# A change to a kernel

A Trainium2 kernel in Tile for eight cores. Each change is traced through the code before it is run; then its result is given, and at the end why.

## The inputs

From the reference program:

~~~python
D_MODEL = 1024
BATCH = 1
SEQ = 1024
DEPTH = 1
CTX_LEN = 256
GRID_W = 64
CHUNK = 2 * GRID_W
ROWS_PER_CHUNK = CHUNK // GRID_W
D_SSM = D_MODEL // 2
SSM_GROUP = 16
N_SSM_GROUPS = D_SSM // SSM_GROUP
SSM_STATE = 64
D_SGU = D_MODEL // 2
N_SGU_GROUPS = 8
SGU_GROUP = D_SGU // N_SGU_GROUPS
D_IN = 2 * D_SSM + 3 * D_SGU + 2 * D_MODEL
DEEPNORM_ALPHA = (2.0 * DEPTH) ** 0.25
DEEPNORM_BETA = (8.0 * DEPTH) ** -0.25
LN_EPS = 1e-6
DT_MIN = 1e-3
DT_MAX = 1e-1
kernel_name = 'hybrid_s5_sgu_parallel_gated_prefix_dit'
~~~

The reference program's inputs, by name, type and shape, before any split over the cores:

~~~text
x: bfloat16 [1, 1024, 1024]
c: bfloat16 [1, 1024]
ctx: bfloat16 [1, 256, 1024]
c_ctx: bfloat16 [1024]
w_mod: bfloat16 [1, 1024, 3072]
b_mod: bfloat16 [1, 3072]
w_in: bfloat16 [1, 1024, 4608]
b_in: bfloat16 [1, 4608]
ssm_lam_re: bfloat16 [1, 2, 32, 64]
ssm_lam_im: bfloat16 [1, 2, 32, 64]
ssm_log_dt: bfloat16 [1, 2, 32]
ssm_b_re: bfloat16 [1, 2, 32, 64, 16]
ssm_b_im: bfloat16 [1, 2, 32, 64, 16]
ssm_c_re: bfloat16 [1, 2, 32, 16, 64]
ssm_c_im: bfloat16 [1, 2, 32, 16, 64]
ssm_d: bfloat16 [1, 512]
glu_w: bfloat16 [1, 512, 512]
glu_b: bfloat16 [1, 512]
sgu_ln_g: bfloat16 [1, 512]
sgu_ln_b: bfloat16 [1, 512]
sgu_w: bfloat16 [1, 8, 128, 128]
sgu_b: bfloat16 [1, 8, 128]
w_branch_a: bfloat16 [1, 512, 1024]
w_branch_b: bfloat16 [1, 512, 1024]
w_out: bfloat16 [1, 1024, 1024]
b_out: bfloat16 [1, 1024]
ln_g: bfloat16 [1, 1024]
ln_b: bfloat16 [1, 1024]
~~~

## The kernel

This version passes the check below. Parts that the changes do not touch are left out, as marked.

~~~python
import math
from concourse import mybir
import concourse.bass as bass
import concourse.masks as masks
from concourse.replica_groups import get_cc_xor_peer_info
ALL = ("core_a", "core_b", "hbm")
ALPHA = 2.0 ** 0.25
EPS = 1e-6
MAGIC = 1.5 * 2.0 ** 23
TWO_PI = 6.283184
AF = mybir.ActivationFunctionType
OP = mybir.AluOpType
BF = mybir.dt.bfloat16
F32 = mybir.dt.float32
def input_shard_spec():
    return {
        "x": (None, ALL, None),
        "ctx": (None, ALL, None),
        "w_mod": (None, None, ALL),
        "b_mod": (None, ALL),
        "sgu_ln_g": (None, ALL),
        "sgu_ln_b": (None, ALL),
        "sgu_w": (None, ALL, None, None),
        "sgu_b": (None, ALL, None),
    }
def kernel(tc, ins, outs):
    nc = tc.nc
    V, S, P, T, SY = nc.vector, nc.scalar, nc.gpsimd, nc.tensor, nc.sync
    GRP = [list(range(8))]
    out = outs[0]
    with tc.sbuf_pool(name="sb", bufs=1) as sb, tc.psum_pool(name="ps", bufs=8) as pp:
        body(tc, ins, out, sb, pp)
def body(tc, ins, out, sb, pp):
    nc = tc.nc
    V, S, P, T, SY = nc.vector, nc.scalar, nc.gpsimd, nc.tensor, nc.sync
    GRP = [list(range(8))]
    cnt = [0]
    def t(shape, dt=BF):
        cnt[0] += 1
        return sb.tile(shape, dt, name=f"t{cnt[0]}")
    def ps():
        return pp.tile([128, 512], F32, name="bank")
    def psb():
        return pp.tile([128, 1024], BF, name="bank")
# ... lines 45 to 48 left out
    YB = t([128, 4, 128])
    ZG = t([128, 16, 128])
    GG = t([128, 4, 128])
    fin = t([128, 8, 1024])
    shared = [modAll[:], uR[:], hT[0][:], hT[1][:], stA[:], YB[:], ZG[:], GG[:], fin[:]]
    with tc.manual_schedule(), tc.collective(replica_groups=GRP, shared_outs=shared, sems=16) as cc:
        slots = list(cc.sems)
        def xchg(dst, src, **kw):
            recv = slots.pop()
            inc = cc.remote_dma_broadcast_einops(dst, src, remote_sem=recv, **kw)
            cc.wait_inc(recv, inc, acquire=[dst])
        x_sb = t([128, 1024])
        c_sb = t([32, 1024])
        c_nat = t([16, 128])
        wmod = t([128, 8, 384])
        bmod = t([1, 384])
        lam = t([8, 2, 2, 64]); ldt = t([128, 8])
        w_in = ins["w_in"][0].rearrange("(k p) n -> p k n", p=128)
        wu = t([128, 8, 512]); wz = t([128, 8, 512])
        B1 = t([128, 8, 16]); B2 = t([128, 8, 16])
        Cn = t([128, 192])
        rows = t([19, 128]); grow = t([8, 128]); borow = t([1, 1024])
        ogB = t([128, 1024]); obB = t([128, 1024])
        wv = t([128, 8, 192]); wg = t([128, 8, 256])
        bvrow = t([1, 192])
        sw_nat = t([128, 128])
        lng = t([128, 64]); lnb = t([128, 64])
        gluw = t([128, 4, 512])
        wo = t([128, 8, 1024])
        b_in = ins["b_in"][:, :]
        r8 = lambda a: a.rearrange("o (k p) -> (o k) p", p=128)
        dmy = t([1, 2], F32)
        V.memset(dmy[:], 0.0)
        wmv = ins["w_mod"][0].rearrange("(k p) n -> p k n", p=128)
        SY.dma_start(out=c_nat[0:8, :], in_=r8(ins["c"][:, :]))
        S.dma_start(out=c_nat[8:16, :], in_=ins["c_ctx"].rearrange("(k p) -> k p", p=128))
        SY.dma_start(out=wmod[:, 0:4], in_=wmv[:, 0:4])
        S.dma_start(out=c_sb[:], in_=ins["ctx"][0])
        S.dma_start(out=x_sb[:], in_=ins["x"][0])
        S.dma_start(out=wmod[:, 4:8], in_=wmv[:, 4:8])
        S.activation(dmy[:, 0:1], dmy[:, 1:2], AF.Tanh)
        pid = SY.partition_id()
        own = lambda key, sfx: ins[key].rearrange("o d (j s) %s -> (o d j) s %s" % (sfx, sfx), s=8)[:, bass.ds(pid, 1)]
        SY.dma_start(out=ldt[:], in_=own("ssm_log_dt", "").rearrange("q s -> s q").broadcast_to([128, 8]))
        for i, key in enumerate(("ssm_lam_re", "ssm_lam_im")):
            SY.dma_start(out=lam[:, i], in_=own(key, "p").broadcast_to([8, 2, 64]))
        SY.dma_start(out=bmod[:], in_=ins["b_mod"][:, :])
        SY.dma_start(out=B1[0:64], in_=own("ssm_b_re", "p c").rearrange("q s p c -> p (q s) c"))
        SY.dma_start(out=B1[64:128], in_=own("ssm_b_im", "p c").rearrange("q s p c -> p (q s) c"))
        SY.dma_start(out=Cn[:, 0:64], in_=own("ssm_c_re", "h p"))
        SY.dma_start(out=Cn[:, 64:128], in_=own("ssm_c_im", "h p"))
        SY.dma_start(out=rows[0:8, :], in_=r8(b_in[:, 0:1024]))
        idb = t([128, 128]); idf = t([128, 128], F32)
        masks.make_identity(nc, idf[:])
        warm = wz[:, 0, :]; V.memset(warm, 0.0)
        nhalf = t([128, 8], F32); V.memset(nhalf[:], -0.5)
        ones = t([1, 128]); V.memset(ones[:], 1.0)
        sg = t([128, 1], F32); nsg = t([128, 1], F32)
        V.memset(sg[0:64, :], -1.0); V.memset(sg[64:128, :], 1.0)
        V.memset(nsg[0:64, :], 1.0); V.memset(nsg[64:128, :], -1.0)
        halfpi = t([128, 1], F32); V.memset(halfpi[:], math.pi / 2)
        n2pi = t([128, 1], F32)
# ... lines 111 to 118 left out
        OO = [t([128, 4, 24, 16]) for _ in range(2)]
# ... lines 120 to 123 left out
        P.memset(OO[1][:, :, 17:24, :], 0.0)
        def dummies(n, src=None):
            pw = ps()
            for _ in range(n):
                if src is None:
                    T.matmul(pw[:], lhsT=wz[:, 0, 0:128], rhs=warm, start=True, stop=True)
                else:
                    T.matmul(pw[:, 0:384], lhsT=src[:, 0, 0:128], rhs=src[:, 0, :], start=True, stop=True)
        dummies(6)
        xh = t([128, 1024]); ysb = t([64, 16, 64]); ch = ysb[0:32].rearrange('p i c -> p (i c)'); cst = t([32, 4], F32)
        ct = t([16, 128], F32); cs = t([16, 128]); sc = t([128, 16])
        stx = t([128, 2, 6], F32); stc = t([32, 2, 6], F32); mvx = t([128, 2], F32); rx = t([128, 1], F32)
        dtb = t([128, 8], F32)
        S.activation(ct[:], c_nat[:], AF.Tanh, scale=0.5)
        V.bn_stats(stc[:, 0], c_sb[:, 0:512])
        V.scalar_tensor_tensor(ct[:], ct[:], 1.0, c_nat[:], OP.add, OP.mult)
        V.bn_stats(stc[:, 1], c_sb[:, 512:1024])
        V.tensor_scalar(cs[:], ct[:], 0.5, None, OP.mult)
        pc = psb()
        T.transpose(pc[:, 0:16], cs[:], idb[0:16, 0:16])
        V.bn_aggr(cst[:, 0:2], stc[:].rearrange("p a b -> p (a b)"))
        V.bn_stats(stx[:, 0], x_sb[:, 0:512])
        V.tensor_copy(sc[:], pc[:, 0:16])
        V.tensor_scalar(cst[:, 2:3], cst[:, 1:2], EPS, None, OP.add)
        V.bn_stats(stx[:, 1], x_sb[:, 512:1024])
        P.tensor_tensor(cst[:, 3:4], cst[:, 2:3], nhalf[0:32, 0:1], OP.pow)
        V.bn_aggr(mvx[:], stx[:].rearrange("p a b -> p (a b)"))
        V.tensor_scalar(ch, c_sb[:], cst[:, 0:1], cst[:, 3:4], OP.subtract, OP.mult)
        V.tensor_scalar(rx[:], mvx[:, 1:2], EPS, None, OP.add)
        P.tensor_tensor(rx[:], rx[:], nhalf[:, 0:1], OP.pow)
        S.activation(dtb[:], ldt[:], AF.Exp)
        pms = [ps() for _ in range(3)]
        for kh in range(2):
            for m in range(3):
                for k in range(4 * kh, 4 * kh + 4):
                    T.matmul(pms[m][:, 0:2], lhsT=wmod[:, k, m * 128:(m + 1) * 128], rhs=sc[:, k::8], start=(k == 0), stop=False)
        for m in range(3):
            T.matmul(pms[m][:, 0:2], lhsT=bmod[:, m * 128:(m + 1) * 128], rhs=ones[:, 0:2], start=False, stop=True)
        mod_s = t([128, 6], F32)
        for m in range(3):
            V.tensor_copy(mod_s[:, 2 * m:2 * m + 2], pms[m][:, 0:2])
        pz = ps()
        for i in range(2):
            T.matmul(pz[:, 8 * i:8 * i + 8], lhsT=lam[:, i].rearrange("q a p -> q (a p)"), rhs=idb[0:8, 0:8], start=True, stop=True)
        zT = t([128, 4, 8], F32)
        zr, psi, lr, li = (zT[:, j, :] for j in range(4))
        rr = t([128, 8], F32)
        sh17 = [128, 8, 17]
        pa = t(sh17, F32); pb = t(sh17, F32); ex = t(sh17, F32); mag = t(sh17, F32)
        sn = t(sh17, F32); co = t(sh17, F32)
        den = t([128, 8], F32); tmp = t([128, 8], F32); tm2 = t([128, 8], F32); nr = t([128, 8], F32)
        fr = t([128, 8], F32); fi = t([128, 8], F32)
        mt17 = Mt[:, 0:17].unsqueeze(1).broadcast_to(sh17)
        V.tensor_copy(zT[:, 2:4, :], pz[:, 0:16].rearrange("p (a b) -> p a b", a=2))
        V.tensor_tensor(zr, lr, dtb[:], OP.mult)
        V.scalar_tensor_tensor(psi, li, 1.0 / (2 * math.pi), dtb[:], OP.mult, OP.mult)
        V.tensor_tensor(ex[:], zr.unsqueeze(2).broadcast_to(sh17), mt17, OP.mult)
        S.activation(mag[:], ex[:], AF.Exp)
        V.tensor_scalar(rr[:], psi, MAGIC, MAGIC, OP.add, OP.subtract)
        V.tensor_scalar(xh[:], x_sb[:], mvx[:, 0:1], rx[:], OP.subtract, OP.mult)
        pxt = [psb(), psb()]; pct = psb()
        pB = ps(); pC = psb()
        for k in range(8):
            T.transpose(pct[:, k * 32:(k + 1) * 32], ch[:, k * 128:(k + 1) * 128], idb[0:32, 0:32])
        for k in range(8):
            T.transpose(pxt[k % 2][:, k // 2 * 128:k // 2 * 128 + 128], xh[:, k * 128:(k + 1) * 128], idb[:])
        xchg(modAll[:], mod_s[:], repeat="R p f -> S p R f")
        modv = modAll[:].rearrange("p r (m v) -> p (r m) v", v=2)
        for kh in range(2):
            P.tensor_copy(wu[:, 4 * kh, 0:1], mod_s[:, 0:1])
            SY.dma_start(out=wu[:, 4 * kh:4 * kh + 4], in_=w_in[:, 4 * kh:4 * kh + 4, 0:512])
        P.tensor_copy(wv[:, 0, 0:1], mod_s[:, 0:1])
        P.tensor_copy(wv[:, 0, 64:65], mod_s[:, 0:1])
        P.tensor_copy(wv[:, 0, 128:129], mod_s[:, 0:1])
        for j in range(3):
            SY.dma_start(out=wv[:, :, 64 * j:64 * j + 64], in_=w_in[:, :, bass.ds(pid * 64 + 1024 + 512 * j, 64)])
        SY.dma_start(out=wg[:], in_=w_in[:, :, bass.ds(pid * 256 + 2560, 256)])
        SY.dma_start(out=rows[15:19, :], in_=ins["ssm_d"][:, :].rearrange("o (j s c) -> (o j) s c", s=8, c=16)[:, bass.ds(pid, 1), :].broadcast_to([4, 8, 16]))
        SY.dma_start(out=rows[8:12, :], in_=r8(ins["glu_b"][:, :]))
        SY.dma_start(out=rows[12:14, :], in_=b_in[:, 2560:4608].rearrange("o (s j n) -> (o j) s n", s=8, j=2)[:, bass.ds(pid, 1), :])
        SY.dma_start(out=rows[14:15, :], in_=ins["sgu_b"][0])
        SY.dma_start(out=bvrow[:].rearrange("o (j n) -> o j n", j=3), in_=b_in[:, 1024:2560].rearrange("o (j n) -> o j n", j=3)[:, :, bass.ds(pid * 64, 64)])
        V.tensor_tensor(psi, psi, rr[:], OP.subtract)
        V.tensor_tensor(den[:], lr, lr, OP.mult)
        V.tensor_tensor(pa[:], psi.unsqueeze(2).broadcast_to(sh17), mt17, OP.mult)
        V.tensor_tensor(tmp[:], li, li, OP.mult)
        V.tensor_scalar(pb[:], pa[:], MAGIC, MAGIC, OP.add, OP.subtract)
        V.tensor_tensor(den[:], den[:], tmp[:], OP.add)
        V.tensor_tensor(pa[:], pa[:], pb[:], OP.subtract)
        V.reciprocal(den[:], den[:])
        sh80 = [128, 8, 80]
        fa = t(sh80, F32); fb = t(sh80, F32); dec = t(sh80, F32)
# ... lines 216 to 226 left out
        Pr = t(sh17, F32); Pi = t(sh17, F32)
        ar, ai = Pr[:, :, 1], Pi[:, :, 1]
        sc1 = t([128, 8, 2], F32)
        Q4 = t([128, 4, 8, 16], F32)
        hx = t([128, 8, 160])
        cx1 = t([128, 8, 32])
        vec = t([128, 8], F32); vech = t([128, 8], F32)
        CC = t([128, 2, 8, 16])
        V.tensor_scalar(B2[:].rearrange("p q c -> p (q c)"), pB[:, 0:128], sg[:], None, OP.mult)
        V.tensor_copy(vec[:], pC[:, 512:520])
        V.tensor_scalar(sc1[:], modv[:, 8:16, :], 1.0, None, OP.add)
        V.tensor_tensor(Pr[:], mag[:], co[:], OP.mult)
        V.tensor_tensor(Pi[:], mag[:], sn[:], OP.mult)
        V.tensor_tensor(cx1[:], pct[:, 0:256].rearrange("p (k t) -> p k t", k=8), sc1[:, :, 1:2].broadcast_to([128, 8, 32]), OP.mult)
        fsteps = [lambda: V.tensor_scalar(nr[:], ar, 1.0, None, OP.subtract),
                  lambda: V.tensor_tensor(tmp[:], ai, li, OP.mult),
                  lambda: V.tensor_tensor(fi[:], ai, lr, OP.mult),
                  lambda: V.tensor_tensor(fr[:], nr[:], lr, OP.mult),
                  lambda: V.tensor_tensor(tm2[:], nr[:], li, OP.mult),
                  lambda: V.tensor_tensor(fr[:], fr[:], tmp[:], OP.add),
                  lambda: V.tensor_tensor(fi[:], fi[:], tm2[:], OP.subtract),
                  lambda: V.tensor_tensor(fr[:], fr[:], den[:], OP.mult),
                  lambda: V.tensor_tensor(fi[:], fi[:], den[:], OP.mult)]
        hd = lambda k: (hx[:, k, 0:128], pxt[k % 2][:, k // 2 * 128:k // 2 * 128 + 128])
        for k in (1, 3, 5, 7):
            o, i_ = hd(k)
            S.activation(o, i_, AF.Identity, scale=sc1[:, k, 0:1], bias=modv[:, k, 0:1])
        for n, k in enumerate((0, 2, 4, 6)):
            o, i_ = hd(k)
            V.tensor_scalar(o, i_, sc1[:, k, 0:1], modv[:, k, 0:1], OP.mult, OP.add)
            if n == 0:
                V.tensor_tensor(hx[:, :, 128:160], cx1[:], modv[:, 0:8, 1:2].broadcast_to([128, 8, 32]), OP.add)
            for f_ in fsteps[2 * n:2 * n + 2]:
                f_()
        fsteps[8]()
        frb = fr[:].unsqueeze(2).broadcast_to([128, 8, 16]); fib = fi[:].unsqueeze(2).broadcast_to([128, 8, 16])
        Qr = t([128, 8, 16], F32); Qi = t([128, 8, 16], F32)
        V.tensor_tensor(Q4[:, 0], Pr[:, :, 0:16], frb, OP.mult)
        V.tensor_tensor(Q4[:, 1], Pi[:, :, 0:16], fib, OP.mult)
        V.tensor_tensor(Q4[:, 2], Pi[:, :, 0:16], frb, OP.mult)
        V.tensor_tensor(Qr[:], Q4[:, 0], Q4[:, 1], OP.subtract)
        V.tensor_tensor(Q4[:, 3], Pr[:, :, 0:16], fib, OP.mult)
        V.tensor_tensor(Qi[:], Q4[:, 2], Q4[:, 3], OP.add)
        V.tensor_scalar(vech, vec[:], 0.5, None, OP.mult)
        V.tensor_scalar(CC[:, 0].rearrange("p q h -> p (q h)"), pC[:, 0:128], nsg[:], None, OP.mult)
        V.tensor_scalar(CC[:, 1].rearrange("p q h -> p (q h)"), pC[:, 128:256], -1.0, None, OP.mult)
        GT = [t([128, 4, 16, 16]) for _ in range(2)]
        gx = t([128, 2, 2, 4, 17, 16]); gt2 = t([128, 4, 17, 16])
        def widen(ev, s_, cr, ci, n):
            sh = [128, 4, n, 16]
            for i, c_ in enumerate((cr, ci)):
                o, i_ = gx[:, s_, i, :, 0:n, :], c_.unsqueeze(3).broadcast_to(sh)
                if ev is S:
                    S.activation(o, i_, AF.Identity)
                else:
                    ev.tensor_copy(o, i_)
        def outer(s_, dst, w1, w2, n):
            sh = [128, 4, n, 16]
            V.tensor_tensor(dst, gx[:, s_, 0, :, 0:n, :], w1.unsqueeze(2).broadcast_to(sh), OP.mult)
            V.tensor_tensor(gt2[:, :, 0:n, :], gx[:, s_, 1, :, 0:n, :], w2.unsqueeze(2).broadcast_to(sh), OP.mult)
            V.tensor_tensor(dst, dst, gt2[:, :, 0:n, :], OP.add)
        qsl = [slice(0, 4), slice(4, 8)]
        rvG = [slice(15, None, -1), slice(0, 16)]
        rvO = [slice(0, 17), slice(16, None, -1)]
        ood = [OO[0][:, :, 7:24, :], OO[1][:, :, 0:17, :]]
        OF, OR = OO
        GL = t([128, 8, 2, 192])
# ... lines 294 to 313 left out
        SY.dma_start(out=wz[:], in_=w_in[:, :, 512:1024])
        SY.dma_start(out=sw_nat[:], in_=ins["sgu_w"][0, 0])
        SY.dma_start(out=lng[:], in_=ins["sgu_ln_g"][:, :].broadcast_to([128, 64]))
        SY.dma_start(out=lnb[:], in_=ins["sgu_ln_b"][:, :].broadcast_to([128, 64]))
        SY.dma_start(out=borow[:], in_=ins["b_out"][:, :])
        SY.dma_start(out=gluw[:], in_=ins["glu_w"][0].rearrange("(j p) n -> p j n", p=128))
        SY.dma_start(out=ogB[:], in_=ins["ln_g"][:, :].broadcast_to([128, 1024]))
        SY.dma_start(out=obB[:], in_=ins["ln_b"][:, :].broadcast_to([128, 1024]))
# ... lines 322 to 325 left out
        P.memset(dec[:, :, 0:1], 0.0)
        def relayout(g, ev):
            pr_ = ps()
            for i in range(8):
                T.matmul(pr_[:, 0:160], lhsT=sel[:, 112 - 16 * i:240 - 16 * i], rhs=uRv[:, :, g, i, :], start=(i == 0), stop=(i == 7))
            pv_ = pr_[:, 0:160].rearrange("p (r n) -> p r n", n=20)
            dsts = ((ut[:, g, :, 16:80], 0, 16, 8), (ut[:, g, :, 0:16], 16, 20, 2), (ut[:, g, :, 80:96], 16, 20, 2))
            for dst, lo, hi, n in dsts:
                o, i_ = dst.rearrange("p a (r n) -> p a r n", n=n), pv_[:, :, lo:hi].rearrange("p r (a n) -> p a r n", a=2)
                if ev is V:
                    V.tensor_copy(o, i_)
                else:
                    S.activation(o, i_, AF.Identity)
        def glt(d):
            pg = psb()
            for g in range(4):
                for a in range(2):
                    s_ = (g * 2 + a) * 128
                    T.transpose(pg[:, s_:s_ + 128], GT[d][:, g, 8 * a:8 * a + 8, :].rearrange("p i c -> p (i c)"), idb[:])
            pgv = pg[:].rearrange("p (g a s) -> p g a s", g=4, a=2)
            S.activation(GL[:, qsl[d], :, 0:128], pgv, AF.Identity)
            S.activation(GL[:, qsl[d], :, 128:192], pgv[:, :, :, 0:64], AF.Identity)
        widen(S, 1, Qr[:, qsl[1], rvG[1]], Qi[:, qsl[1], rvG[1]], 16)
        outer(0, GT[0][:], B1[:, qsl[0], :], B2[:, qsl[0], :], 16)
        outer(1, GT[1][:], B1[:, qsl[1], :], B2[:, qsl[1], :], 16)
        widen(P, 0, Pr[:, qsl[0], rvO[0]], Pi[:, qsl[0], rvO[0]], 17)
        widen(P, 1, Pr[:, qsl[1], rvO[1]], Pi[:, qsl[1], rvO[1]], 17)
        dummies(8, wmod)
        relayout(0, V); relayout(1, V); relayout(2, S); relayout(3, V)
        glt(0)
        S.activation(fb[:], fa[:], AF.Abs)
        S.activation(rotn[:], fa[:], AF.Sin, scale=n2pi[:])
        S.activation(cosT[:], fb[:], AF.Sin, scale=-TWO_PI, bias=halfpi[:])
        wst = t(sh80); wt2 = t(sh80); hp = t(sh80)
        HH = [t([128, 4, 64]) for _ in range(2)]
        h1 = wt2[:, :, 0:64]; h2 = t([128, 8, 64])
        pvs = [None, None]
        def states(d):
            pvs[d] = [ps(), ps()]
            for w_, off in ((0, 0), (1, 64)):
                for g in range(4):
                    for a in range(2):
                        rhs = ut[:, g, a, 0:80] if d == 0 else ut[:, g, a, 95:15:-1]
                        T.matmul(pvs[d][w_][:, 80 * g:80 * g + 80], lhsT=GL[:, 4 * d + g, a, off:off + 128], rhs=rhs, start=(a == 0), stop=(a == 1))
# ... lines 370 to 380 left out
        def sgu_in(kp):
            pw = ps()
            for k2 in range(2):
                tk = 2 * kp + k2
                o = pw[:, 192 * k2:192 * k2 + 192]
                for k in range(8):
                    T.matmul(o, lhsT=hT[k // 4][:, tk, k % 4, :], rhs=wv[:, k, :], start=(k == 0), stop=False)
                T.matmul(o, lhsT=ones[:, 0:128], rhs=bvrow[:], start=False, stop=True)
            return pw
        def sgu_act(kp, pw):
            pv = pw[:, 0:384].rearrange("p (k n) -> p k n", k=2)
            ks = slice(2 * kp, 2 * kp + 2)
            S.activation(guv[:, ks, :], pv[:, :, 0:128], AF.Gelu_apprx_tanh)
            S.activation(tz[:, ks, :], pv[:, :, 128:192], AF.Tanh, scale=0.5)
        def sgu_dve(kp, pw):
            pv = pw[:, 0:384].rearrange("p (k n) -> p k n", k=2)
            ks = slice(2 * kp, 2 * kp + 2)
            for k2 in range(2):
                V.bn_stats(st[:, 2 * kp + k2, :], guv[:, 2 * kp + k2, 64:128])
            V.scalar_tensor_tensor(uz[:, ks, :], tz[:, ks, :], 1.0, pv[:, :, 128:192], OP.add, OP.mult)
        def gates(j, hf):
            pg = ps()
            for k in range(8):
                T.matmul(pg[:], lhsT=wg[:, k, 128 * j:128 * j + 128], rhs=hT[k // 4][:, 4 * hf:4 * hf + 4, k % 4, :], start=(k == 0), stop=(k == 7))
            S.activation(tg[:, j, 512 * hf:512 * hf + 512], pg[:], AF.Tanh, scale=0.5, bias=vech2[:, 12 + j:13 + j])
        KK = t([128, 4, 3, 128])
        TT = t([16, 4, 240])
        g4 = lambda a: a.rearrange("p (g n) -> p g n", g=4)
        states(0)
        S.activation(dmy[:, 0:1], dmy[:, 1:2], AF.Gelu_apprx_tanh)
        glt(1)
        pw0 = sgu_in(0)
        states(1)
        fl = lambda a: a.rearrange("p a b -> p (a b)")
        outer(0, ood[0], CC[:, 0, qsl[0], :], CC[:, 1, qsl[0], :], 17)
        outer(1, ood[1], CC[:, 0, qsl[1], :], CC[:, 1, qsl[1], :], 17)
        for d in range(2):
            qs = qsl[d]
            pvw = [pvs[d][w_][:, 0:320].rearrange("p (g n) -> p g n", g=4) for w_ in range(2)]
            V.tensor_tensor(wst[:, qs], pvw[0], cosT[:, qs], OP.mult)
            V.tensor_tensor(wt2[:, qs], pvw[1], rotn[:, qs], OP.mult)
            V.tensor_tensor(wst[:, qs], wst[:, qs], wt2[:, qs], OP.add)
            V.tensor_tensor_scan(fl(hp[:, qs]), fl(dec[:, qs]), fl(wst[:, qs]), 0.0, OP.mult, OP.add)
            P.tensor_tensor(h1[:, qs], hp[:, qs, 15:79], cosT[:, qs, 15:79], OP.mult)
# ... lines 425 to 438 left out
        for g in range(4):
            T.matmul(pk1[:, 128 * g:128 * g + 128], lhsT=GT[0][:, g, 8:16, :], rhs=OF[:, g, 8:16, :], start=True, stop=True)
        S.activation(KK[:, :, 2, :], g4(pk1[:]), AF.Identity)
        pk2 = ps()
        for i in range(8):
            T.matmul(pk2[:], lhsT=sel[:, 112 - 16 * i:240 - 16 * i], rhs=TT[:, :, 112 - 16 * i:240 - 16 * i], start=(i == 0), stop=(i == 7))
        S.activation(KK[:, :, 1, :], g4(pk2[:]), AF.Identity)
        sgu_act(0, pw0)
        pw1 = sgu_in(1)
        sgu_act(1, pw1)
        pw2 = sgu_in(2)
        sgu_act(2, pw2)
        for d in range(2):
            ph_ = ps()
            qs = qsl[d]
            T.matmul(ph_[:, 0:256], lhsT=perm[:], rhs=hp[:, qs, 15:79], start=True, stop=True)
            V.tensor_tensor(h2[:, qs], ph_[:, 0:256].rearrange("p (g n) -> p g n", g=4), rotn[:, qs, 15:79], OP.mult)
            V.tensor_tensor(HH[d][:] if d == 0 else HH[d][:, :, ::-1], h1[:, qs], h2[:, qs], OP.subtract)
        sgu_dve(0, pw0)
        sgu_dve(1, pw1)
        pw3 = sgu_in(3)
        swT = t([128, 128])
        g_sb = t([64, 1024])
        gv = g_sb[:].rearrange("p (n a i) -> p a i n", a=2, i=8)
        for gp in range(2):
            py = ps()
            for g2 in range(2):
                g = gp * 2 + g2
# ... lines 467 to 484 left out
                T.transpose(pyt[0:64, 64 * i:64 * i + 64], ysb[:, 8 * a + i, :], idb[0:64, 0:64])
            S.activation(gv[:, a], pyt[0:64, 0:512].rearrange("p (i n) -> p i n", i=8), AF.Gelu_apprx_tanh)
        xchg(GG[:], g_sb[:], rearrange="R (j c) (S t) -> S (R c) j t", sizes=dict(c=16, S=8))
        sgu_dve(2, pw2)
        sgu_act(3, pw3)
        sgu_dve(3, pw3)
        xchg(stA[:], st[:].rearrange("p k s -> p (k s)"), repeat="R p f -> S p R f")
        S.activation(swT[:], pq[:, 0:128], AF.Identity)
        V.tensor_copy(grow[:], pgt[0:8, 0:128])
        wov = ins["w_out"][0].rearrange("(k p) n -> p k n", p=128)
        tz2 = t([128, 4, 128]); sz = t([128, 4, 128])
        pz2 = [ps(), ps()]
        for j in range(4):
            pj = pz2[j % 2][:, 128 * (j // 2):128 * (j // 2) + 128]
# ... lines 499 to 506 left out
        for q in range(4):
            SY.dma_start(out=wo[:, 2 * q:2 * q + 2], in_=wov[:, 2 * q:2 * q + 2])
        V.scalar_tensor_tensor(sz[:], tz2[:], 1.0, sz[:], OP.add, OP.mult)
        V.tensor_tensor(uz[:], uz[:], guv[:, :, 0:64], OP.mult)
        gates(0, 0)
        sel8 = t([8, 8, 128])
        P.tensor_copy(sel8[:], idb[0:8, 0:8].unsqueeze(2).broadcast_to([8, 8, 128]))
        stv = stA[:].rearrange("p r (k s) -> p k r s", s=6)
        mvv = t([128, 8, 2], F32)
# ... lines 516 to 529 left out
        for k in range(8):
            V.tensor_scalar(vn[:, k, :], guv[:, k, 64:128], mvv[:, k, 0:1], rv[:, k:k + 1], OP.subtract, OP.mult)
        V.tensor_tensor(vn[:], vn[:], lng[:].unsqueeze(1).broadcast_to([128, 8, 64]), OP.mult)
        V.tensor_tensor(vn[:], vn[:], lnb[:].unsqueeze(1).broadcast_to([128, 8, 64]), OP.add)
        gates(0, 1)
        pvm = ps()
        T.matmul(pvm[:], lhsT=swT[:], rhs=vn[:], start=True, stop=True)
        yb = t([128, 8, 64])
        V.scalar_tensor_tensor(yb[:].rearrange("p k c -> p (k c)"), pvm[:], vec2[:, 14:15], uz[:].rearrange("p k c -> p (k c)"), OP.add, OP.mult)
        for jo in range(4):
            V.scalar_tensor_tensor(ya[:, jo, :], th[:, jo, :], 1.0, ya[:, jo, :], OP.add, OP.mult)
        gB = t([128, 1024], F32)
        for hf in range(2):
# ... lines 543 to 549 left out
        ybT = xh[0:64, :]
        V.tensor_copy(ybT, pyb[0:64, :])
        xchg(YB[:], ybT, rearrange="R (j c) (S t) -> S (R c) j t", sizes=dict(c=16, S=8))
        gates(1, 0); gates(1, 1)
        xchg(ZG[:], tg[:], rearrange="R p e (S t) -> S p (R e) t", sizes=dict(S=8))
        m4 = hx[:, :, 0:128]; ma = guv
        r4 = lambda a: a.rearrange("p (r t) -> p r t", r=4)
        pas, pbs = [], []
        for hf in range(2):
            pa_ = ps(); pas.append(pa_)
            for r in range(4):
                for j in range(4):
                    T.matmul(pa_[:, 128 * r:128 * r + 128], lhsT=wa[:, j, 512 * hf + 128 * r:512 * hf + 128 * r + 128], rhs=ya[:, j, :], start=(j == 0), stop=(j == 3))
        for hf in range(2):
# ... lines 564 to 567 left out
        for hf in range(2):
            hs = slice(4 * hf, 4 * hf + 4)
            V.scalar_tensor_tensor(ma[:, hs, :], ZG[:, hs, :], 1.0, r4(pas[hf][:]), OP.add, OP.mult)
            V.scalar_tensor_tensor(m4[:, hs, :], ZG[:, 8 + 4 * hf:12 + 4 * hf, :], 1.0, r4(pbs[hf][:]), OP.add, OP.mult)
            V.tensor_tensor(m4[:, hs, :], m4[:, hs, :], ma[:, hs, :], OP.add)
        z = t([128, 1024], F32)
        st2 = t([128, 2, 6], F32)
        four = t([1, 128]); V.memset(four[:], 4.0)
        pos = [ps(), ps()]
        for hf in range(2):
            sl = slice(512 * hf, 512 * hf + 512)
            T.matmul(pos[hf][:], lhsT=four[:], rhs=borow[:, sl], start=True, stop=False)
            for k in range(8):
                T.matmul(pos[hf][:], lhsT=m4[:, k, :], rhs=wo[:, k, sl], start=False, stop=(k == 7))
        for hf in range(2):
            sl = slice(512 * hf, 512 * hf + 512)
            V.tensor_tensor(gB[:, sl], pos[hf][:], gB[:, sl], OP.mult)
            V.scalar_tensor_tensor(z[:, sl], x_sb[:, sl], ALPHA, gB[:, sl], OP.mult, OP.add)
            V.bn_stats(st2[:, hf], z[:, sl])
        mvz = t([128, 2], F32); rz = t([128, 1], F32)
        V.bn_aggr(mvz[:], st2[:].rearrange("p a b -> p (a b)"))
        V.tensor_scalar(rz[:], mvz[:, 1:2], EPS, None, OP.add)
        P.tensor_tensor(rz[:], rz[:], nhalf[:, 0:1], OP.pow)
        o_sb = xh
        for hf in range(2):
            sl = slice(512 * hf, 512 * hf + 512)
            V.scalar_tensor_tensor(z[:, sl], z[:, sl], mvz[:, 0:1], ogB[:, sl], OP.subtract, OP.mult)
        for hf in range(2):
            sl = slice(512 * hf, 512 * hf + 512)
            V.scalar_tensor_tensor(o_sb[:, sl], z[:, sl], rz[:], obB[:, sl], OP.mult, OP.add)
        fslots = [slots.pop() for _ in range(8)]
        for arm in tc.SwitchCoreId([mybir.EngineType.Pool], n=128):
            me = arm.logical % 8
            p = get_cc_xor_peer_info(arm.logical, me)
            cc.remote_dma(fin[:, me, :], o_sb[:], remote_sem=fslots[me], pid=p.peer_pid, routing_id=p.peer_routing_id, dma_engine_mask=p.peer_dma_mask)
            if me == 0:
                for x_ in range(8):
                    q = get_cc_xor_peer_info(arm.logical, x_)
                    cc.wait_inc(fslots[x_], bin(q.peer_dma_mask).count("1"), acquire=[fin[:, x_, :]])
        with tc.If(nc.partition_id() == 0):
            for r in range(8):
                (SY if r % 2 == 0 else S).dma_start(out=out[0, 128 * r:128 * r + 128, :], in_=fin[:, r, :])
~~~

## The check

Each version is built for the chip and then run in the instruction-level simulator with its race detector on. The run must end, and the outputs must be finite and agree with the reference within bounds. A version can fail by a data race, a semaphore race, a deadlock, NaN or inf, wrong values, a read of memory that it has not written, or a refusal by the build. The simulator fills memory that was never written with NaN and refuses most reads of bytes that still belong to an earlier tile. Tile gives a tile its slot at its first write; tiles of one tag take their slots in the order in which the code first writes them, while other ready work may be reordered; a deadlock over slots is found when the kernel is built.

## Change 1, to the kernel above

~~~diff
--- before.py
+++ after.py
@@ -51,7 +51,7 @@
     GG = t([128, 4, 128])
     fin = t([128, 8, 1024])
     shared = [modAll[:], uR[:], hT[0][:], hT[1][:], stA[:], YB[:], ZG[:], GG[:], fin[:]]
-    with tc.manual_schedule(), tc.collective(replica_groups=GRP, shared_outs=shared, sems=16) as cc:
+    with tc.manual_schedule(), tc.collective(replica_groups=GRP, shared_outs=shared, sems=24) as cc:
         slots = list(cc.sems)
         def xchg(dst, src, **kw):
             recv = slots.pop()
@@ -70,7 +70,7 @@
         rows = t([19, 128]); grow = t([8, 128]); borow = t([1, 1024])
         ogB = t([128, 1024]); obB = t([128, 1024])
         wv = t([128, 8, 192]); wg = t([128, 8, 256])
-        bvrow = t([1, 192])
+        bvrow = t([128, 192])
         sw_nat = t([128, 128])
         lng = t([128, 64]); lnb = t([128, 64])
         gluw = t([128, 4, 512])
@@ -93,6 +93,7 @@
         for i, key in enumerate(("ssm_lam_re", "ssm_lam_im")):
             SY.dma_start(out=lam[:, i], in_=own(key, "p").broadcast_to([8, 2, 64]))
         SY.dma_start(out=bmod[:], in_=ins["b_mod"][:, :])
+        SY.dma_start(out=wu[:, 0:4], in_=w_in[:, 0:4, 0:512])
         SY.dma_start(out=B1[0:64], in_=own("ssm_b_re", "p c").rearrange("q s p c -> p (q s) c"))
         SY.dma_start(out=B1[64:128], in_=own("ssm_b_im", "p c").rearrange("q s p c -> p (q s) c"))
         SY.dma_start(out=Cn[:, 0:64], in_=own("ssm_c_re", "h p"))
@@ -103,6 +104,9 @@
         warm = wz[:, 0, :]; V.memset(warm, 0.0)
         nhalf = t([128, 8], F32); V.memset(nhalf[:], -0.5)
         ones = t([1, 128]); V.memset(ones[:], 1.0)
+        four = t([1, 128]); V.memset(four[:], 4.0)
+        row0 = t([128, 128]); P.memset(row0[:], 0.0); P.memset(row0[0:1, :], 1.0)
+        P.memset(bvrow[:], 0.0)
         sg = t([128, 1], F32); nsg = t([128, 1], F32)
         V.memset(sg[0:64, :], -1.0); V.memset(sg[64:128, :], 1.0)
         V.memset(nsg[0:64, :], 1.0); V.memset(nsg[64:128, :], -1.0)
@@ -135,23 +139,23 @@
         stx = t([128, 2, 6], F32); stc = t([32, 2, 6], F32); mvx = t([128, 2], F32); rx = t([128, 1], F32)
         dtb = t([128, 8], F32)
         S.activation(ct[:], c_nat[:], AF.Tanh, scale=0.5)
+        V.scalar_tensor_tensor(ct[:], ct[:], 1.0, c_nat[:], OP.add, OP.mult)
         V.bn_stats(stc[:, 0], c_sb[:, 0:512])
-        V.scalar_tensor_tensor(ct[:], ct[:], 1.0, c_nat[:], OP.add, OP.mult)
-        V.bn_stats(stc[:, 1], c_sb[:, 512:1024])
         V.tensor_scalar(cs[:], ct[:], 0.5, None, OP.mult)
         pc = psb()
         T.transpose(pc[:, 0:16], cs[:], idb[0:16, 0:16])
+        V.bn_stats(stc[:, 1], c_sb[:, 512:1024])
+        V.tensor_copy(sc[:], pc[:, 0:16])
         V.bn_aggr(cst[:, 0:2], stc[:].rearrange("p a b -> p (a b)"))
         V.bn_stats(stx[:, 0], x_sb[:, 0:512])
-        V.tensor_copy(sc[:], pc[:, 0:16])
         V.tensor_scalar(cst[:, 2:3], cst[:, 1:2], EPS, None, OP.add)
+        P.tensor_tensor(cst[:, 3:4], cst[:, 2:3], nhalf[0:32, 0:1], OP.pow)
         V.bn_stats(stx[:, 1], x_sb[:, 512:1024])
-        P.tensor_tensor(cst[:, 3:4], cst[:, 2:3], nhalf[0:32, 0:1], OP.pow)
         V.bn_aggr(mvx[:], stx[:].rearrange("p a b -> p (a b)"))
-        V.tensor_scalar(ch, c_sb[:], cst[:, 0:1], cst[:, 3:4], OP.subtract, OP.mult)
         V.tensor_scalar(rx[:], mvx[:, 1:2], EPS, None, OP.add)
         P.tensor_tensor(rx[:], rx[:], nhalf[:, 0:1], OP.pow)
         S.activation(dtb[:], ldt[:], AF.Exp)
+        V.tensor_scalar(ch, c_sb[:], cst[:, 0:1], cst[:, 3:4], OP.subtract, OP.mult)
         pms = [ps() for _ in range(3)]
         for kh in range(2):
             for m in range(3):
@@ -161,7 +165,7 @@
             T.matmul(pms[m][:, 0:2], lhsT=bmod[:, m * 128:(m + 1) * 128], rhs=ones[:, 0:2], start=False, stop=True)
         mod_s = t([128, 6], F32)
         for m in range(3):
-            V.tensor_copy(mod_s[:, 2 * m:2 * m + 2], pms[m][:, 0:2])
+            S.activation(mod_s[:, 2 * m:2 * m + 2], pms[m][:, 0:2], AF.Identity)
         pz = ps()
         for i in range(2):
             T.matmul(pz[:, 8 * i:8 * i + 8], lhsT=lam[:, i].rearrange("q a p -> q (a p)"), rhs=idb[0:8, 0:8], start=True, stop=True)
@@ -180,6 +184,7 @@
         V.tensor_tensor(ex[:], zr.unsqueeze(2).broadcast_to(sh17), mt17, OP.mult)
         S.activation(mag[:], ex[:], AF.Exp)
         V.tensor_scalar(rr[:], psi, MAGIC, MAGIC, OP.add, OP.subtract)
+        V.tensor_tensor(psi, psi, rr[:], OP.subtract)
         V.tensor_scalar(xh[:], x_sb[:], mvx[:, 0:1], rx[:], OP.subtract, OP.mult)
         pxt = [psb(), psb()]; pct = psb()
         pB = ps(); pC = psb()
@@ -189,9 +194,8 @@
             T.transpose(pxt[k % 2][:, k // 2 * 128:k // 2 * 128 + 128], xh[:, k * 128:(k + 1) * 128], idb[:])
         xchg(modAll[:], mod_s[:], repeat="R p f -> S p R f")
         modv = modAll[:].rearrange("p r (m v) -> p (r m) v", v=2)
-        for kh in range(2):
-            P.tensor_copy(wu[:, 4 * kh, 0:1], mod_s[:, 0:1])
-            SY.dma_start(out=wu[:, 4 * kh:4 * kh + 4], in_=w_in[:, 4 * kh:4 * kh + 4, 0:512])
+        P.tensor_copy(wu[:, 4, 0:1], mod_s[:, 0:1])
+        SY.dma_start(out=wu[:, 4:8], in_=w_in[:, 4:8, 0:512])
         P.tensor_copy(wv[:, 0, 0:1], mod_s[:, 0:1])
         P.tensor_copy(wv[:, 0, 64:65], mod_s[:, 0:1])
         P.tensor_copy(wv[:, 0, 128:129], mod_s[:, 0:1])
@@ -202,10 +206,9 @@
         SY.dma_start(out=rows[8:12, :], in_=r8(ins["glu_b"][:, :]))
         SY.dma_start(out=rows[12:14, :], in_=b_in[:, 2560:4608].rearrange("o (s j n) -> (o j) s n", s=8, j=2)[:, bass.ds(pid, 1), :])
         SY.dma_start(out=rows[14:15, :], in_=ins["sgu_b"][0])
-        SY.dma_start(out=bvrow[:].rearrange("o (j n) -> o j n", j=3), in_=b_in[:, 1024:2560].rearrange("o (j n) -> o j n", j=3)[:, :, bass.ds(pid * 64, 64)])
-        V.tensor_tensor(psi, psi, rr[:], OP.subtract)
+        SY.dma_start(out=bvrow[0:1].rearrange("o (j n) -> o j n", j=3), in_=b_in[:, 1024:2560].rearrange("o (j n) -> o j n", j=3)[:, :, bass.ds(pid * 64, 64)])
+        V.tensor_tensor(pa[:], psi.unsqueeze(2).broadcast_to(sh17), mt17, OP.mult)
         V.tensor_tensor(den[:], lr, lr, OP.mult)
-        V.tensor_tensor(pa[:], psi.unsqueeze(2).broadcast_to(sh17), mt17, OP.mult)
         V.tensor_tensor(tmp[:], li, li, OP.mult)
         V.tensor_scalar(pb[:], pa[:], MAGIC, MAGIC, OP.add, OP.subtract)
         V.tensor_tensor(den[:], den[:], tmp[:], OP.add)
@@ -232,33 +235,33 @@
         cx1 = t([128, 8, 32])
         vec = t([128, 8], F32); vech = t([128, 8], F32)
         CC = t([128, 2, 8, 16])
-        V.tensor_scalar(B2[:].rearrange("p q c -> p (q c)"), pB[:, 0:128], sg[:], None, OP.mult)
-        V.tensor_copy(vec[:], pC[:, 512:520])
+        S.activation(B2[:].rearrange("p q c -> p (q c)"), pB[:, 0:128], AF.Identity, scale=sg[:])
+        S.activation(vec[:], pC[:, 512:520], AF.Identity)
+        S.activation(CC[:, 0].rearrange("p q h -> p (q h)"), pC[:, 0:128], AF.Identity, scale=nsg[:])
+        S.activation(CC[:, 1].rearrange("p q h -> p (q h)"), pC[:, 128:256], AF.Identity, scale=-1.0)
+        S.activation(vech[:], pC[:, 512:520], AF.Identity, scale=0.5)
+        hd = lambda k: (hx[:, k, 0:128], pxt[k % 2][:, k // 2 * 128:k // 2 * 128 + 128])
         V.tensor_scalar(sc1[:], modv[:, 8:16, :], 1.0, None, OP.add)
-        V.tensor_tensor(Pr[:], mag[:], co[:], OP.mult)
-        V.tensor_tensor(Pi[:], mag[:], sn[:], OP.mult)
-        V.tensor_tensor(cx1[:], pct[:, 0:256].rearrange("p (k t) -> p k t", k=8), sc1[:, :, 1:2].broadcast_to([128, 8, 32]), OP.mult)
-        fsteps = [lambda: V.tensor_scalar(nr[:], ar, 1.0, None, OP.subtract),
-                  lambda: V.tensor_tensor(tmp[:], ai, li, OP.mult),
-                  lambda: V.tensor_tensor(fi[:], ai, lr, OP.mult),
-                  lambda: V.tensor_tensor(fr[:], nr[:], lr, OP.mult),
-                  lambda: V.tensor_tensor(tm2[:], nr[:], li, OP.mult),
-                  lambda: V.tensor_tensor(fr[:], fr[:], tmp[:], OP.add),
-                  lambda: V.tensor_tensor(fi[:], fi[:], tm2[:], OP.subtract),
-                  lambda: V.tensor_tensor(fr[:], fr[:], den[:], OP.mult),
-                  lambda: V.tensor_tensor(fi[:], fi[:], den[:], OP.mult)]
-        hd = lambda k: (hx[:, k, 0:128], pxt[k % 2][:, k // 2 * 128:k // 2 * 128 + 128])
-        for k in (1, 3, 5, 7):
+        for k in (1, 3, 5):
             o, i_ = hd(k)
             S.activation(o, i_, AF.Identity, scale=sc1[:, k, 0:1], bias=modv[:, k, 0:1])
-        for n, k in enumerate((0, 2, 4, 6)):
+        V.tensor_tensor(cx1[:], pct[:, 0:256].rearrange("p (k t) -> p k t", k=8), sc1[:, :, 1:2].broadcast_to([128, 8, 32]), OP.mult)
+        for n, k in enumerate((0, 2, 4, 6, 7)):
             o, i_ = hd(k)
             V.tensor_scalar(o, i_, sc1[:, k, 0:1], modv[:, k, 0:1], OP.mult, OP.add)
             if n == 0:
                 V.tensor_tensor(hx[:, :, 128:160], cx1[:], modv[:, 0:8, 1:2].broadcast_to([128, 8, 32]), OP.add)
-            for f_ in fsteps[2 * n:2 * n + 2]:
-                f_()
-        fsteps[8]()
+        V.tensor_tensor(Pr[:], mag[:], co[:], OP.mult)
+        V.tensor_tensor(Pi[:], mag[:], sn[:], OP.mult)
+        V.tensor_scalar(nr[:], ar, 1.0, None, OP.subtract)
+        V.tensor_tensor(tmp[:], ai, li, OP.mult)
+        V.tensor_tensor(fi[:], ai, lr, OP.mult)
+        V.tensor_tensor(fr[:], nr[:], lr, OP.mult)
+        V.tensor_tensor(tm2[:], nr[:], li, OP.mult)
+        V.tensor_tensor(fr[:], fr[:], tmp[:], OP.add)
+        V.tensor_tensor(fi[:], fi[:], tm2[:], OP.subtract)
+        V.tensor_tensor(fr[:], fr[:], den[:], OP.mult)
+        V.tensor_tensor(fi[:], fi[:], den[:], OP.mult)
         frb = fr[:].unsqueeze(2).broadcast_to([128, 8, 16]); fib = fi[:].unsqueeze(2).broadcast_to([128, 8, 16])
         Qr = t([128, 8, 16], F32); Qi = t([128, 8, 16], F32)
         V.tensor_tensor(Q4[:, 0], Pr[:, :, 0:16], frb, OP.mult)
@@ -267,9 +270,6 @@
         V.tensor_tensor(Qr[:], Q4[:, 0], Q4[:, 1], OP.subtract)
         V.tensor_tensor(Q4[:, 3], Pr[:, :, 0:16], fib, OP.mult)
         V.tensor_tensor(Qi[:], Q4[:, 2], Q4[:, 3], OP.add)
-        V.tensor_scalar(vech, vec[:], 0.5, None, OP.mult)
-        V.tensor_scalar(CC[:, 0].rearrange("p q h -> p (q h)"), pC[:, 0:128], nsg[:], None, OP.mult)
-        V.tensor_scalar(CC[:, 1].rearrange("p q h -> p (q h)"), pC[:, 128:256], -1.0, None, OP.mult)
         GT = [t([128, 4, 16, 16]) for _ in range(2)]
         gx = t([128, 2, 2, 4, 17, 16]); gt2 = t([128, 4, 17, 16])
         def widen(ev, s_, cr, ci, n):
@@ -347,12 +347,15 @@
             S.activation(GL[:, qsl[d], :, 128:192], pgv[:, :, :, 0:64], AF.Identity)
         widen(S, 1, Qr[:, qsl[1], rvG[1]], Qi[:, qsl[1], rvG[1]], 16)
         outer(0, GT[0][:], B1[:, qsl[0], :], B2[:, qsl[0], :], 16)
+        widen(P, 0, Pr[:, qsl[0], rvO[0]], Pi[:, qsl[0], rvO[0]], 17)
         outer(1, GT[1][:], B1[:, qsl[1], :], B2[:, qsl[1], :], 16)
-        widen(P, 0, Pr[:, qsl[0], rvO[0]], Pi[:, qsl[0], rvO[0]], 17)
         widen(P, 1, Pr[:, qsl[1], rvO[1]], Pi[:, qsl[1], rvO[1]], 17)
+        outer(0, ood[0], CC[:, 0, qsl[0], :], CC[:, 1, qsl[0], :], 17)
+        outer(1, ood[1], CC[:, 0, qsl[1], :], CC[:, 1, qsl[1], :], 17)
         dummies(8, wmod)
-        relayout(0, V); relayout(1, V); relayout(2, S); relayout(3, V)
+        relayout(0, S); relayout(1, S); relayout(2, S); relayout(3, S)
         glt(0)
+        dummies(6, wmod)
         S.activation(fb[:], fa[:], AF.Abs)
         S.activation(rotn[:], fa[:], AF.Sin, scale=n2pi[:])
         S.activation(cosT[:], fb[:], AF.Sin, scale=-TWO_PI, bias=halfpi[:])
@@ -385,7 +388,7 @@
                 o = pw[:, 192 * k2:192 * k2 + 192]
                 for k in range(8):
                     T.matmul(o, lhsT=hT[k // 4][:, tk, k % 4, :], rhs=wv[:, k, :], start=(k == 0), stop=False)
-                T.matmul(o, lhsT=ones[:, 0:128], rhs=bvrow[:], start=False, stop=True)
+                T.matmul(o, lhsT=row0[:], rhs=bvrow[:], start=False, stop=True)
             return pw
         def sgu_act(kp, pw):
             pv = pw[:, 0:384].rearrange("p (k n) -> p k n", k=2)
@@ -407,13 +410,10 @@
         TT = t([16, 4, 240])
         g4 = lambda a: a.rearrange("p (g n) -> p g n", g=4)
         states(0)
+        glt(1)
+        states(1)
         S.activation(dmy[:, 0:1], dmy[:, 1:2], AF.Gelu_apprx_tanh)
-        glt(1)
-        pw0 = sgu_in(0)
-        states(1)
         fl = lambda a: a.rearrange("p a b -> p (a b)")
-        outer(0, ood[0], CC[:, 0, qsl[0], :], CC[:, 1, qsl[0], :], 17)
-        outer(1, ood[1], CC[:, 0, qsl[1], :], CC[:, 1, qsl[1], :], 17)
         for d in range(2):
             qs = qsl[d]
             pvw = [pvs[d][w_][:, 0:320].rearrange("p (g n) -> p g n", g=4) for w_ in range(2)]
@@ -443,11 +443,8 @@
         for i in range(8):
             T.matmul(pk2[:], lhsT=sel[:, 112 - 16 * i:240 - 16 * i], rhs=TT[:, :, 112 - 16 * i:240 - 16 * i], start=(i == 0), stop=(i == 7))
         S.activation(KK[:, :, 1, :], g4(pk2[:]), AF.Identity)
+        pw0 = sgu_in(0)
         sgu_act(0, pw0)
-        pw1 = sgu_in(1)
-        sgu_act(1, pw1)
-        pw2 = sgu_in(2)
-        sgu_act(2, pw2)
         for d in range(2):
             ph_ = ps()
             qs = qsl[d]
@@ -455,8 +452,6 @@
             V.tensor_tensor(h2[:, qs], ph_[:, 0:256].rearrange("p (g n) -> p g n", g=4), rotn[:, qs, 15:79], OP.mult)
             V.tensor_tensor(HH[d][:] if d == 0 else HH[d][:, :, ::-1], h1[:, qs], h2[:, qs], OP.subtract)
         sgu_dve(0, pw0)
-        sgu_dve(1, pw1)
-        pw3 = sgu_in(3)
         swT = t([128, 128])
         g_sb = t([64, 1024])
         gv = g_sb[:].rearrange("p (n a i) -> p a i n", a=2, i=8)
@@ -485,9 +480,10 @@
                 T.transpose(pyt[0:64, 64 * i:64 * i + 64], ysb[:, 8 * a + i, :], idb[0:64, 0:64])
             S.activation(gv[:, a], pyt[0:64, 0:512].rearrange("p (i n) -> p i n", i=8), AF.Gelu_apprx_tanh)
         xchg(GG[:], g_sb[:], rearrange="R (j c) (S t) -> S (R c) j t", sizes=dict(c=16, S=8))
-        sgu_dve(2, pw2)
-        sgu_act(3, pw3)
-        sgu_dve(3, pw3)
+        for kp in range(1, 4):
+            pw0 = sgu_in(kp)
+            sgu_act(kp, pw0)
+            sgu_dve(kp, pw0)
         xchg(stA[:], st[:].rearrange("p k s -> p (k s)"), repeat="R p f -> S p R f")
         S.activation(swT[:], pq[:, 0:128], AF.Identity)
         V.tensor_copy(grow[:], pgt[0:8, 0:128])
@@ -508,7 +504,6 @@
             SY.dma_start(out=wo[:, 2 * q:2 * q + 2], in_=wov[:, 2 * q:2 * q + 2])
         V.scalar_tensor_tensor(sz[:], tz2[:], 1.0, sz[:], OP.add, OP.mult)
         V.tensor_tensor(uz[:], uz[:], guv[:, :, 0:64], OP.mult)
-        gates(0, 0)
         sel8 = t([8, 8, 128])
         P.tensor_copy(sel8[:], idb[0:8, 0:8].unsqueeze(2).broadcast_to([8, 8, 128]))
         stv = stA[:].rearrange("p r (k s) -> p k r s", s=6)
@@ -531,7 +526,7 @@
             V.tensor_scalar(vn[:, k, :], guv[:, k, 64:128], mvv[:, k, 0:1], rv[:, k:k + 1], OP.subtract, OP.mult)
         V.tensor_tensor(vn[:], vn[:], lng[:].unsqueeze(1).broadcast_to([128, 8, 64]), OP.mult)
         V.tensor_tensor(vn[:], vn[:], lnb[:].unsqueeze(1).broadcast_to([128, 8, 64]), OP.add)
-        gates(0, 1)
+        gates(0, 0); gates(0, 1); gates(1, 0)
         pvm = ps()
         T.matmul(pvm[:], lhsT=swT[:], rhs=vn[:], start=True, stop=True)
         yb = t([128, 8, 64])
@@ -550,7 +545,7 @@
         ybT = xh[0:64, :]
         V.tensor_copy(ybT, pyb[0:64, :])
         xchg(YB[:], ybT, rearrange="R (j c) (S t) -> S (R c) j t", sizes=dict(c=16, S=8))
-        gates(1, 0); gates(1, 1)
+        gates(1, 1)
         xchg(ZG[:], tg[:], rearrange="R p e (S t) -> S p (R e) t", sizes=dict(S=8))
         m4 = hx[:, :, 0:128]; ma = guv
         r4 = lambda a: a.rearrange("p (r t) -> p r t", r=4)
@@ -571,39 +566,42 @@
             V.scalar_tensor_tensor(m4[:, hs, :], ZG[:, 8 + 4 * hf:12 + 4 * hf, :], 1.0, r4(pbs[hf][:]), OP.add, OP.mult)
             V.tensor_tensor(m4[:, hs, :], m4[:, hs, :], ma[:, hs, :], OP.add)
         z = t([128, 1024], F32)
-        st2 = t([128, 2, 6], F32)
-        four = t([1, 128]); V.memset(four[:], 4.0)
-        pos = [ps(), ps()]
-        for hf in range(2):
-            sl = slice(512 * hf, 512 * hf + 512)
-            T.matmul(pos[hf][:], lhsT=four[:], rhs=borow[:, sl], start=True, stop=False)
+        st2 = t([128, 4, 6], F32)
+        parts = (slice(0, 512), slice(512, 768), slice(768, 1024))
+        pos = [ps() for _ in parts]
+        for sl, po in zip(parts, pos):
+            o = po[:, 0:sl.stop - sl.start]
+            T.matmul(o, lhsT=four[:], rhs=borow[:, sl], start=True, stop=False)
             for k in range(8):
-                T.matmul(pos[hf][:], lhsT=m4[:, k, :], rhs=wo[:, k, sl], start=False, stop=(k == 7))
-        for hf in range(2):
-            sl = slice(512 * hf, 512 * hf + 512)
-            V.tensor_tensor(gB[:, sl], pos[hf][:], gB[:, sl], OP.mult)
+                T.matmul(o, lhsT=m4[:, k, :], rhs=wo[:, k, sl], start=False, stop=(k == 7))
+        for sl, po in zip(parts, pos):
+            V.tensor_tensor(gB[:, sl], po[:, 0:sl.stop - sl.start], gB[:, sl], OP.mult)
             V.scalar_tensor_tensor(z[:, sl], x_sb[:, sl], ALPHA, gB[:, sl], OP.mult, OP.add)
-            V.bn_stats(st2[:, hf], z[:, sl])
+            for q in range(sl.start // 256, sl.stop // 256):
+                V.bn_stats(st2[:, q], z[:, 256 * q:256 * q + 256])
         mvz = t([128, 2], F32); rz = t([128, 1], F32)
         V.bn_aggr(mvz[:], st2[:].rearrange("p a b -> p (a b)"))
         V.tensor_scalar(rz[:], mvz[:, 1:2], EPS, None, OP.add)
         P.tensor_tensor(rz[:], rz[:], nhalf[:, 0:1], OP.pow)
         o_sb = xh
+        fslots = [[slots.pop() for _ in range(8)] for _ in range(2)]
         for hf in range(2):
             sl = slice(512 * hf, 512 * hf + 512)
             V.scalar_tensor_tensor(z[:, sl], z[:, sl], mvz[:, 0:1], ogB[:, sl], OP.subtract, OP.mult)
-        for hf in range(2):
-            sl = slice(512 * hf, 512 * hf + 512)
             V.scalar_tensor_tensor(o_sb[:, sl], z[:, sl], rz[:], obB[:, sl], OP.mult, OP.add)
-        fslots = [slots.pop() for _ in range(8)]
         for arm in tc.SwitchCoreId([mybir.EngineType.Pool], n=128):
             me = arm.logical % 8
             p = get_cc_xor_peer_info(arm.logical, me)
-            cc.remote_dma(fin[:, me, :], o_sb[:], remote_sem=fslots[me], pid=p.peer_pid, routing_id=p.peer_routing_id, dma_engine_mask=p.peer_dma_mask)
+            for hf in range(2):
+                sl = slice(512 * hf, 512 * hf + 512)
+                cc.remote_dma(fin[:, me, sl], o_sb[:, sl], remote_sem=fslots[hf][me], pid=p.peer_pid, routing_id=p.peer_routing_id, dma_engine_mask=p.peer_dma_mask)
             if me == 0:
-                for x_ in range(8):
-                    q = get_cc_xor_peer_info(arm.logical, x_)
-                    cc.wait_inc(fslots[x_], bin(q.peer_dma_mask).count("1"), acquire=[fin[:, x_, :]])
+                for hf in range(2):
+                    for x_ in range(8):
+                        q = get_cc_xor_peer_info(arm.logical, x_)
+                        cc.wait_inc(fslots[hf][x_], bin(q.peer_dma_mask).count("1"), acquire=[fin[:, x_, 512 * hf:512 * hf + 512]])
         with tc.If(nc.partition_id() == 0):
-            for r in range(8):
-                (SY if r % 2 == 0 else S).dma_start(out=out[0, 128 * r:128 * r + 128, :], in_=fin[:, r, :])
+            for hf in range(2):
+                sl = slice(512 * hf, 512 * hf + 512)
+                for r in range(8):
+                    (SY if r % 2 == 0 else S).dma_start(out=out[0, 128 * r:128 * r + 128, sl], in_=fin[:, r, sl])
~~~

### Trace

1. The hunks, in the diff's order.
 - `sems=24` replaces 16. `bvrow` becomes [128,192].
 - A DMA into `wu[:, 0:4]` moves forward on SY.
 - `four`, `row0` and a zeroed `bvrow` are set early.
 - The layernorm and conditioning Vector lines are reordered; `mod_s` copies go to ScalarE.
 - `psi` reduction moves up; one gating `P.tensor_copy` on `wu` goes; the `bvrow` DMA targets `bvrow[0:1]`; `pa` and `den` swap.
 - `B2`, `vec`, `CC`, `vech` evacuations go to ScalarE; `hx` k=7 goes to VectorE; the `fsteps` lambdas become straight lines.
 - `widen(P, 0, ...)` and both `outer(..., ood)` move up; all `relayout` calls use S; `dummies(6, wmod)` is added.
 - `sgu_in` uses `row0`; `glt(1)`, `states(1)` and the four `sgu_in` calls move; the `gates` calls move.
 - The output stage uses three PSUM tiles and four `bn_stats`; the last gather is sent as two halves with 16 semaphores.

2. Does the semaphore list run out? `slots.pop()` is called once per `xchg` and 16 times for `fslots`. The shared buffers other than `fin` are modAll, uR, hT[0], hT[1], stA, YB, ZG and GG: eight exchanges, if each has one. The old sum is 8+8=16, equal to the old constant; the new one is 8+16=24. The hT and uR exchanges are in left-out lines, but the old constant agrees with the count.

3. Can one final wait be met by another half's increment? Core `me` sends half 0 with `fslots[0][me]` and half 1 with `fslots[1][me]`. At core 0, (hf=0, x_=0) waits on slot [0][0], (0,7) on [0][7], (1,7) on [1][7]. Each slot has one sender and one DMA, and the awaited count is the popcount of that pair's mask. The acquired ranges `512*hf:512*hf+512` equal the written ones. The Trainium skill's DMA page warns about two DMAs in flight sharing one semaphore; here none is shared.

4. The stores read `fin[:, r, sl]` only inside the `If` that follows all sixteen waits. Together hf=0 and hf=1 cover columns 0 to 1023 of all eight rows. `o_sb[:, sl]` is fully written by its `scalar_tensor_tensor` before the send, and its write over `xh` follows the YB send of `xh[0:64]` as a tracked local dependence.

5. Who writes `row0` and `bvrow` before the matmul reads them? `P.memset(row0[:], 0.0)`, then row 0 gets 1.0. `P.memset(bvrow[:], 0.0)` covers 128 partitions, and the SY DMA then overwrites partition 0 with 3×64=192 values. Those writers overlap as tiles, so they are ordered. The matmul has K=128, M=128, N=192; output row m is sum over k of row0[k,m]·bvrow[k,n] = bvrow[0,n], the same bias as `ones` gave. Rows 1 to 127 are zeros, not NaN.

6. `wu`: the early DMA fills k=0..3, and the later one k=4..7 after the small Pool copy into `wu[:, 4, 0:1]`. Those bytes are overwritten by the DMA. All eight k rows are written.

7. Conditioning order: `ct` is still written by Tanh, multiplied, scaled to `cs`, then transposed. Both `stc` halves precede `bn_aggr`. `ch` comes after the pow into `cst[:, 3:4]` and before its transposes. `mod_s` is written by S for m=0,1,2 from three separate banks, before `xchg(modAll...)`. `rr` is read from the unreduced `psi`, and the subtraction follows on the same engine. `pa` follows it, so its value is unchanged.

8. ScalarE evacuations: `sg` and `nsg` are [128,1] F32, legal as a per-partition scale; PSUM sources are readable by ScalarE and destinations are SBUF. `vech` now comes straight from `pC[:, 512:520]` times 0.5. Does it lose the bf16 value? `pC` is bf16 and `vec` is F32, so the number is the same. The fills of `pB` and `pC` are in left-out lines before these reads, as the old reads also required.

9. PSUM sharing of `pxt[1]`: k=1,3,5 are read by S and k=7 by V, one bank, two engines. The Trainium skill's PSUM page states that even two reads collide. Is the pair ordered? It is one tile, and Tile serializes a same-bank pair of two engines within a tensor. S's three reads precede V's in the code, and S waits only for `sc1` and `modv`, already issued on V, so no cycle arises.

10. The straightened steps: `nr`, `tmp`, `fi`, `fr`, `tm2`, then the two combinations and two `den` products keep the old sequence, and `Pr`, `Pi` come before `ar`, `ai` are read. `sc1` is on V before both its users.

11. `gx` reuse: `outer(0, GT[0])` reads `gx[:, 0]`, then Pool widens 17 columns into it; `outer(1, GT[1])` reads `gx[:, 1]`, then Pool widens that. The two `ood` outers on V follow both. P waits for V's first outer and V later waits for P, with nothing of P's behind V's wait. `CC` is already written by S. `OO` ranges 7:24 and 0:17 are unchanged.

12. Can PSUM slots deadlock? `relayout` 0..3 take four banks, each read by S; `glt(0)` takes one; the dummy tile has no reader and is released by TensorE's own completion. S reads in the same order as T writes. Then `states(0)` takes two, `glt(1)` one, `states(1)` two; previously `pw0` was held open as well, so pressure falls.

13. Late slots: `pq` and `pgt` are evacuated after the sgu loop. Their allocation is left out, but printed live tiles there are only those plus the `pyt` pair and one `pw0` per trip: kp=1, 2, 3 each with S and V reads issued right after. Readers of a `pw0` wait only for earlier work. Two column groups in one bank (0:192, 192:384) run one after the other, so the second start destroys no open sum. `st` rows 0..7 are all written before the stA exchange.

14. Gates: (0,0), (0,1), (1,0), (1,1) all fill `tg` before `xchg(ZG...)`, each read by S alone. Three banks before `pvm` do not depend on `pvm`.

15. Output: parts of 512, 256 and 256 columns each own a bank starting at column 0, with matmul N at most 512. `q` runs 0,1 then 2 then 3 of `st2[:, 4, 6]`, equal counts, so `bn_aggr` gives the full mean and variance. `four` is memset once early. With `pas` and `pbs` that is seven banks at most, under eight.

16. SBUF growth is 256 B for `row0` and 32 B for `st2`; `bvrow` already reserved its bytes on all partitions. The total cannot be formed from the printed lines.

17. Weighing: no fault followed. The riskiest new access is V's read of `pxt[1]` for k=7 beside S's reads, closed by Tile's same-bank ordering; next is the semaphore count, closed by 8+16=24. The forecast is a pass, with left-out lines the remaining uncertainty.

Verdict before the run: it passes the check (chance of passing: 82 in 100).

### Result

The version passed the check.

## Why change 1 passed

A near version read memory that it had not written, or went out of bounds:

~~~text
concourse.bass_interp.WorkerFailure: Worker process crashed during simulation: 1 (exit code 1), 2 (exit code 1), 3 (exit code 1), 4 (exit code 1), 5 (exit code 1), 6 (exit code 1), 7 (exit code 1), 8 (exit code 1)
Worker 1 raised RuntimeError: Attempt to read data for sbuf tensor t93_405 (id: 98) accessed memory that's partially uninitialized
(The other workers' errors are in this exception's `raised`, and on stderr.)
~~~

From that version to this one:

~~~diff
--- before.py
+++ after.py
@@ -348,9 +348,9 @@
         widen(S, 1, Qr[:, qsl[1], rvG[1]], Qi[:, qsl[1], rvG[1]], 16)
         outer(0, GT[0][:], B1[:, qsl[0], :], B2[:, qsl[0], :], 16)
+        widen(P, 0, Pr[:, qsl[0], rvO[0]], Pi[:, qsl[0], rvO[0]], 17)
         outer(1, GT[1][:], B1[:, qsl[1], :], B2[:, qsl[1], :], 16)
+        widen(P, 1, Pr[:, qsl[1], rvO[1]], Pi[:, qsl[1], rvO[1]], 17)
         outer(0, ood[0], CC[:, 0, qsl[0], :], CC[:, 1, qsl[0], :], 17)
         outer(1, ood[1], CC[:, 0, qsl[1], :], CC[:, 1, qsl[1], :], 17)
-        widen(P, 0, Pr[:, qsl[0], rvO[0]], Pi[:, qsl[0], rvO[0]], 17)
-        widen(P, 1, Pr[:, qsl[1], rvO[1]], Pi[:, qsl[1], rvO[1]], 17)
         dummies(8, wmod)
         relayout(0, S); relayout(1, S); relayout(2, S); relayout(3, S)
~~~

What separates the two versions is the reuse of `gx`. Its shape `[128, 2, 2, 4, 17, 16]` has 17 columns per half. `widen(S, 1, ..., 16)` and the `outer` calls for `GT` use only `0:16`, while the `ood` outers use n=17 and so read column 16 as well. The printed line that fills all 17 columns of half 0 is `widen(P, 0, Pr[:, qsl[0], rvO[0]], ..., 17)`, and half 1 has the matching call. This version places each after its `GT` outer and before `outer(0, ood[0], ...)`, so column 16 is written first. In the code before the change, both 17-wide widens also came ahead of the `ood` outers.

The near version differs only in putting both Pool widens after those outers. Tile orders accesses to overlapping bytes as the code writes them, so the outers read first: column 16 had no earlier writer. The message, "partially uninitialized" for `t93_405`, fits that; it names neither `gx` nor the instruction, but the moved widens write only `gx` and nothing else differs, so by elimination the tile is `gx`. Columns 0 to 15 would have held the values widened for `GT` instead of the powers in `Pr` and `Pi`, so wrong values would have followed too (not run). The rule on unwritten memory is the checker's; the order comes from the code.

On a chip. No chip run of this version is shown, and a pass in the simulator leaves that open.

The trace in hindsight. Step 11 decided it: "Pool widens 17 columns into it", with the `ood` outers after both. It did not say that column 16 has no other printed writer, and step 17 ranked `pxt[1]` as the riskiest access instead.

Step 9 is false in "S waits only for `sc1` and `modv`, already issued on V": the ScalarE reads also need TensorE's transposes into `pxt[1]`, and `modv` arrives through `xchg(modAll[:], ...)`, not from V. Eight exchanges and sixteen final slots give 8+16=24, as step 17 has it. Step 12 speaks of one dummy tile, but `dummies` is now called twice there and each call takes a bank. Step 10's "both its users" is miscounted: `sc1` feeds three code sites, nine instructions (3 on S, `cx1`, 5 on V).

Steps 2, 8, 12, 13 and 15 rested partly on left-out lines: exchanges, `pB`/`pC` fills, bank use, `pbs`. The run settles these for the simulator, along with the SBUF sum left open in step 16.

To carry over. When a change moves the consumer of a reused scratch tile, compare the width it reads with the width each earlier writer filled, and check that the widest fill stands before it in the code.
